# A change to a kernel

A Trainium2 kernel in raw Bass. Each change is traced through the code before it is run; then its result is given, and at the end why.

## The inputs

From the reference program:

~~~python
D_MODEL = 1024
BATCH = 1
SEQ = 512
DEPTH = 2
CHUNK = 64
HEAD_DIM = 64
ROPE_THETA = 10000.0
RMS_EPS = 1e-6
A_Q_HEADS = 8
A_KV_HEADS = 2
A_WINDOW = 128
A_WINDOW_CHUNKS = A_WINDOW // CHUNK
B_HEADS = 4
B_LEFT_CHUNKS = 8
REL_CLIP = 128
C_HEADS = 4
C_BLOCK = 128
D_FF = 2816
CONV_WIDTH = 3
A_Q = A_Q_HEADS * HEAD_DIM
A_KV = A_KV_HEADS * HEAD_DIM
B_HD = B_HEADS * HEAD_DIM
C_HD = C_HEADS * HEAD_DIM
IN_SPLITS = [A_Q, A_KV, A_KV, B_HD, B_HD, B_HD, C_HD, C_HD, C_HD, C_HEADS]
N_IN = sum(IN_SPLITS)
N_BRANCH = 3
kernel_name = "hybrid_gated_swa_chunkrel_fox_convglu"
_drawn_inputs = setup_inputs
def setup_inputs(seed: int = 0) -> dict:
    key = jax.random.key(seed)
    ks = jax.random.split(key, 20)
    f32 = jnp.float32
    def nrm(k, shape, scale):
        return jax.random.normal(k, shape, f32) * scale
    L = DEPTH
    return {
        "x": nrm(ks[0], (BATCH, SEQ, D_MODEL), 1.0),
        "norm1_g": 1.0 + nrm(ks[1], (L, D_MODEL), 0.02),
        "w_in": nrm(ks[2], (L, D_MODEL, N_IN), D_MODEL ** -0.5),
        "b_f": 3.0 + nrm(ks[3], (L, C_HEADS), 0.5),
        "sinks": nrm(ks[4], (L, A_Q_HEADS), 0.5),
        "rel_bias": nrm(ks[5], (L, B_HEADS, 2 * REL_CLIP + 1), 0.1),
        "w_gate": nrm(ks[6], (L, D_MODEL, N_BRANCH * D_MODEL), D_MODEL ** -0.5),
        "b_gate": nrm(ks[7], (L, N_BRANCH * D_MODEL), 0.02),
        "w_br_a": nrm(ks[8], (L, A_Q, D_MODEL), A_Q ** -0.5),
        "w_br_b": nrm(ks[9], (L, B_HD, D_MODEL), B_HD ** -0.5),
        "w_br_c": nrm(ks[10], (L, C_HD, D_MODEL), C_HD ** -0.5),
        "w_out": nrm(ks[11], (L, D_MODEL, D_MODEL), D_MODEL ** -0.5),
        "norm2_g": 1.0 + nrm(ks[12], (L, D_MODEL), 0.02),
        "w_up": nrm(ks[13], (L, D_MODEL, 2 * D_FF), D_MODEL ** -0.5),
        "conv_w": nrm(ks[14], (L, CONV_WIDTH, 2 * D_FF), CONV_WIDTH ** -0.5),
        "conv_b": nrm(ks[15], (L, 2 * D_FF), 0.02),
        "w_down": nrm(ks[16], (L, D_FF, D_MODEL), D_FF ** -0.5),
        "final_g": 1.0 + nrm(ks[17], (D_MODEL,), 0.02),
    }
def setup_inputs(seed=0):
    import zlib
    import numpy as np
    out = dict(_drawn_inputs(seed))
    spreads = {}
    factors = {'norm1_g': 5.404,
     'sinks': 8.0,
     'rel_bias': 6.722,
     'b_gate': 8.0,
     'norm2_g': 2.786,
     'final_g': 2.873}
    for name, (base, spread) in spreads.items():
        noise = np.random.default_rng([zlib.crc32(name.encode()), seed]).standard_normal(out[name].shape)
        drawn = base * np.exp(spread * noise) if base else spread * noise
        out[name] = __import__('jax').numpy.asarray(drawn.astype(out[name].dtype))
    for name, factor in factors.items():
        out[name] = (out[name] * factor).astype(out[name].dtype)
    return out
~~~

## The kernel

This version passes the check below. Parts that the changes do not touch are left out, as marked.

~~~python
from contextlib import ExitStack
import concourse.bass as bass
import numpy as np
from concourse import mybir
F32 = mybir.dt.float32
F32R = mybir.dt.float32r
ACT = mybir.ActivationFunctionType
ALU = mybir.AluOpType
P = 128
L = 2
S = 512
D = 1024
C = D // P
T = S // P
HD = 64
Q_SCALE = HD ** -0.5
# ... lines 17 to 22 left out
HALVES = (12, 10)
# ... lines 24 to 31 left out
WIN = [("win", i) for i in range(18)]
GATES = [u for b in range(3) for p in range(C // 2)
         for u in (("gate", b, 2 * p), ("gate", b, 2 * p + 1), ("proj", b, p))]
WOUT = [("wout", m) for m in range(C)]
MIX = WIN + GATES + WOUT
NMIX = len(MIX)
NUP = 2 * FF
NDOWN = 2 * 2 * C
UNITS = NMIX + NUP + NDOWN
PROJ_K = (A_PAIRS, B_PAIRS, C_PAIRS)
PROJ_K0 = (0, A_PAIRS, A_PAIRS + B_PAIRS)
Q_WIN = {0: 0, 1: 1, 2: 2, 3: 3, 6: 4, 7: 5, 12: 6, 13: 7}
K_WIN = {4: 0, 8: 1, 9: 2, 14: 3, 15: 4}
V_WIN = {5: 0, 10: 1, 11: 2, 16: 3, 17: 4}
ROPE = [0, 1, 2, 3, 4]
V_AT = {7: 0, 12: 1, 13: 2, 18: 3, 19: 4}
AUG_AT = 15
REL_AT = 14
F_AT = (3, 2)
MEAN_AT = (1, 0)
CHUNK = 64
CHUNKS = S // CHUNK
A_STEPS = [(g, c) for g in range(A_PAIRS // 2) for c in range(CHUNKS)]
NA = len(A_STEPS)
STEPS = A_STEPS + [(p, t, s) for p in range(A_PAIRS, PAIRS) for t in range(T) for s in range(2)]
NSTEP = len(STEPS)
# ... lines 58 to 64 stand in the diff
QK_UNIT = 6
BURSTS = [4 * b + 3 for b in range(NA // 4)] + [NA + 8 * b + 7 for b in range(B_PAIRS + C_PAIRS)]
def steps_per_unit():
    last_a = NA + PV
    done = [0 if u < 6 else min(last_a, round(last_a * (u - 6) / 13)) for u in range(20)]
    done += [last_a + min(NSTEP - NA, round((NSTEP - NA) * (u - 19) / 24)) for u in range(20, NMIX)]
    first = [0] + done[:-1]
    return [b - a for a, b in zip(first, done)], first
N_STEPS, STEP0 = steps_per_unit()
def groups_of_mixer():
    ahead, inside, g = {}, {}, 0
    for u, unit in enumerate(MIX):
        ahead[u] = []
        if V_AT.get(u, 0) > 0:
            ahead[u].append(("v", V_AT[u], g))
            g += 1
        if u == AUG_AT:
            ahead[u] += [("aug", 0, g), ("aug", 1, g + 1)]
            g += 2
        n = 2 if unit[0] == "proj" else 1
        inside[u] = list(range(g, g + n))
        g += n
    return ahead, inside, g
AHEAD, INSIDE, GMIX = groups_of_mixer()
NBANK = 4
assert GMIX % NBANK == 0 and NMIX % SPL == 0 and NUP % RAW == 0 and NDOWN % RAW == 0
def const_array():
# ... lines 92 to 98 left out
    spread1 = np.zeros((P, 2))
    for f in range(4):
        for part in range(2):
            spread1[32 * f + 2 + part, 0] = spread1[32 * f + part, 1] = 1.0
    parts["spread1"] = spread1
    parts["own_rows"] = np.arange(P)[:, None] // 32 == np.arange(4)[None, :]
    parts["own_half"] = np.arange(P)[:, None] // HD == np.arange(2)[None, :]
    parts["eps"] = np.full((P, 1), EPS)
    return np.concatenate([parts[n] for n in CONST_AT], 1).astype(np.float32)
CONST_AT, CONST_COLS = {}, 0
for _name, _n in (("ident", P), ("mean", P), ("mask_b", P), ("mask_c", S),
                  ("spread1", 2), ("own_rows", 4), ("own_half", 2), ("eps", 1)):
    CONST_AT[_name] = (CONST_COLS, _n)
    CONST_COLS += _n
def spread_array():
    spread = np.zeros((4, 2, 2, P), np.float32)
    for f in range(4):
        for part in range(2):
            spread[f, 0, part, 32 * f + part] = 1.0
            spread[f, 1, part, 32 * f + 2 + part] = -1.0
    return spread.reshape(4, 4 * P)
def rotary_table():
    inv = np.float32(10000.0) ** (-np.arange(0, HD, 2, dtype=np.float32) / np.float32(HD))
    ang = np.arange(S, dtype=np.float32)[None, :] * inv.astype(np.float32)[:, None]
    rows = np.tile(ang, (P // (HD // 2), 1)).astype(np.float64)
# ... lines 124 to 130 stand in the diff
    return max(0, c - 1) * CHUNK
def turned_at(step):
    if step < NA:
        return STEPS[step][1] * P
    return sum(width(i) for i in range(NA + (step - NA) // 8 * 8 + step % 2, step, 2))
TURNED = max(turned_at(i) + width(i) for i in range(NSTEP))
def unit_cols(u):
    return PROJ_K[u[1]] * 2 * P if u[0] == "proj" else SLOT
def raw_slot(n):
    return n % RAW if n < NMIX else (n - NMIX) % RAW
RAW_PER_LAYER = [sum(1 for n in range(UNITS) if raw_slot(n) == s) for s in range(RAW)]
RAW_AT_FFN = [sum(1 for n in range(NMIX) if raw_slot(n) == s) for s in range(RAW)]
class Signal:
    def __init__(self, sem, per_layer, head=0):
        self.sem, self.per_layer, self.head = sem, per_layer, head
    def at(self, layer, n):
        return layer * self.per_layer + (n + 1 + self.head)
def build(nc, A):
    with ExitStack() as ctx:
        def sb(name, shape, dt=F32):
            return ctx.enter_context(nc.sbuf_tensor(name, shape, dt))
        def ps(name):
            return ctx.enter_context(nc.psum_tensor(name, [P, S], F32))
        def sem(name):
            return ctx.enter_context(nc.semaphore(name))
        def signal(name, per_layer, head=0):
# ... lines 157 to 159 left out
        act2 = sb("act2", [P, HALVES[0], 2, S], F32R)
# ... lines 161 to 182 left out
        spread1, own_rows, own_half, eps = const("spread1"), const("own_rows"), const("own_half"), const("eps")
# ... lines 184 to 187 left out
        wf = sb("wf", [P, C, 4])
        wf_st = sb("wf_st", [P, C, 36], F32R)
        wf_hi, wf_lo = wf_st[:, :, 0:4], wf_st[:, :, 32:36]
        stat = sb("stat", [P, 2, T])
        mx = sb("mx", [P, 8])
        nmx = sb("nmx", [P, 8])
        sums = sb("sums", [P, 8])
        sink_e = sb("sink_e", [P, 8])
        rsum = sb("rsum", [P, 8])
        nsink = sb("nsink", [P, 4])
        hi_f = hg[:, 0].bitcast(F32)
        x_in = q[:, :, :].rearrange("p c s -> p (c s)").rearrange("p (t d) -> p t d", t=T)
        out_st = x_in
        spread_in = v[0:4, 0].rearrange("p t d -> p (t d)")
        sq = [probT[:, i, 0:S] for i in range(2)]
        ssum = prob[2]
        f_lin, f_aux, f_min, f_cum = prob[0], prob[1], prob[2], probT[:, 0, 0:S]
        y_sum = [[prob[t][:, :] for t in range(T)], [rel[:, t, :] for t in range(T)]]
        y_gained = [out_st[:, t, 0:S] for t in range(T)]
        gain_row, junk = tab[:, :, :].rearrange("p i s -> p (i s)"), tmp[0][:, :]
        rot, vt = tmp, tmp[1]
        q_st = [act2[:, p] for p in range(PAIRS)]
        f_part = [act2[0:4, PAIRS - 1, i, :] for i in range(2)]
        acc = [q[:, m, :] for m in range(6)] + [k[:, 0, :], v[:, 0].rearrange("p t d -> p (t d)")]
        MERGED_AT = [0, 1, 2, 3, 4, 5, 8, 9]
# ... lines 213 to 222 stand in the diff
        def k_st(kc, s):
            return act2[:, PAIRS + 2 * (kc % 2) + s]
        HP = S + 2
        pads = q[:, :, :].rearrange("p c s -> p (c s)")[:, 0:4 * HP].rearrange("p (i s) -> p i s", i=4)
        hpad = [[pads[:, 2 * i + j, :] for j in range(2)] for i in range(2)]
        cv = [[k[:, 2 * i + j, :] for j in range(2)] for i in range(2)]
        th = [v[:, j].rearrange("p t d -> p (t d)") for j in range(2)]
        bank = [ps(f"dense{i}") for i in range(NBANK)]
        bank_s = [ps("scores0"), ps("scores1")]
        bank_t = ps("turned")
        bank_y = ps("branch")
        bank_r = [bank_s[0], bank_s[1], bank_t, bank_y]
        raw_in = [sem(f"raw_in{i}") for i in range(RAW)]
        warm = sem("warm")
        late_in = sem("late_in")
        half_in = sem("half_in")
        half_hi = sem("half_hi")
        half_lo = sem("half_lo")
        gains_in = sem("gains_in")
        const_in = sem("const_in")
        x_in_s = [sem(f"x_in{i}") for i in range(C // 2)]
        tab_in = sem("tab_in")
        small_in = sem("small_in")
        wf_in = sem("wf_in")
        relrow_in = sem("relrow_in")
# ... lines 248 to 269 left out
        qk_hi = signal("qk_hi", QK_AT[GROUPS])
        qk_lo = signal("qk_lo", QK_AT[GROUPS])
# ... lines 272 to 283 left out
        scores = signal("scores", NSTEP, 1)
# ... lines 285 to 345 left out
        for n_, u_ in enumerate(MIX):
            for kind_, c_, g_ in AHEAD[n_]:
                freed[g_] = ({"v": v_done, "aug": aug}[kind_], c_)
            for i_, g_ in enumerate(INSIDE[n_]):
                if u_[0] == "win":
                    freed[g_] = (rope_cos, u_[1]) if u_[1] in ROPE else (qkv, u_[1])
                elif u_[0] == "gate":
                    freed[g_] = (gate_x, u_[1] * C + u_[2])
                elif u_[0] == "proj":
# ... lines 355 to 362 left out
        def down_order(half):
            u = 0
            for m4 in range(0, C, 4):
                for part in range(2):
                    for m in range(m4, m4 + 4):
                        yield u, m, part
                        u += 1
        @block.sync
        def _(sp):
# ... lines 372 to 402 left out
            def load_down(l, half):
                cols = HALVES[half] // 2 * P
                for u, m, part in down_order(half):
# ... lines 406 to 408 left out
                    sp.dma_start(raw[:, s, 0:cols], A[f"w_down{half}"][l, 2 * m + part]).then_inc(raw_in[s], 16)
            def load_layer_head(l):
                sp.wait_ge(scores.sem, scores.at(l, -1))
# ... lines 412 to 459 left out
        def _(pe):
            mm = nc.tensor.matmul
            pe.sem_inc(used.sem, used.head)
            pe.sem_inc(turned.sem, turned.head)
            pe.sem_inc(pv.sem, pv.head)
            pe.sem_inc(scores.sem, scores.head)
            pe.sem_inc(v_turn.sem, v_turn.head)
            def split_mm(out, col, s, xhi, xlo, start, stop, m=P):
                a, b = whi[:, s, col:col + m], wlo[:, s, col:col + m]
                mm(out, a, xhi, start=start, stop=False)
                mm(out, a, xlo, start=False, stop=False)
                return mm(out, b, xhi, start=False, stop=stop)
            def bank_free(l, g):
                if g < NBANK:
                    pe.wait_ge(h_new.sem, h_new.at(l, g - NBANK))
                else:
                    sig, e = freed[g - NBANK]
                    pe.wait_ge(sig.sem, sig.at(l, e))
            def mean_squares(l, e):
                pe.wait_ge(ssum_done.sem, ssum_done.at(l, e * C - 1))
                mm(bank_t[:, :], mean, ssum[:, :], start=True, stop=True).then_inc(ms.sem, 1)
            def scores_free(l, i):
                if 0 <= i - 2 < NA:
                    pe.wait_ge(s_exp.sem, s_exp.at(l, i - 2))
                else:
                    pe.wait_ge(s_max.sem, s_max.at(l, i - 2))
            def step_scores_a(l, i):
                g, c = STEPS[i]
# ... lines 488 to 500 stand in the diff
                p, t, s = STEPS[i]
                w = width(i)
                scores_free(l, i)
                kc = p - 3
                k0 = 0
                forget = p >= A_PAIRS + B_PAIRS
                if s == 0 and t == 0:
                    pe.wait_ge(qk_lo.sem, qk_lo.at(l, QK_AT[p - 1] - 1))
                    if forget:
                        pe.wait_ge(aug.sem, aug.at(l, 1))
                b = bank_s[i % 2]
                n = w
                a, kk = q_st[p][:, s, t * P:(t + 1) * P], k_st(kc, s)
                mm(b[:, 0:n], a, kk[:, 0, k0:k0 + n], start=True, stop=False)
                last = mm(b[:, 0:n], a, kk[:, 1, k0:k0 + n], start=False, stop=not forget)
                if forget:
                    f = 2 * (p - A_PAIRS - B_PAIRS) + s
                    last = mm(b[:, 0:n], fq[:, f, t * P:(t + 1) * P], fk[:, 0:n], start=False, stop=True)
                last.then_inc(scores.sem, 1)
            def step_turn(l, i):
                pe.wait_ge(s_norm.sem, s_norm.at(l, i))
                pe.wait_ge(p_t.sem, p_t.at(l, i - 1))
                if i == 0:
                    pe.wait_ge(v_done.sem, v_done.at(l, 0))
                for j in range(width(i) // P):
# ... lines 526 to 528 left out
            def chunks_pv(l, b):
# ... lines 530 to 532 left out
                for c in range(4 * (b % 2), 4 * (b % 2) + 4):
                    k0 = window(c)
                    keys = v_odd[:, k0 // P, :] if k0 % P else v[:, 0, k0 // P, :]
                    for s in range(2):
                        r = slice(s * HD, (s + 1) * HD)
                        last = mm(pair(bank_y[r, :])[:, :, c % 4 * CHUNK:(c % 4 + 1) * CHUNK], keys[:, r],
                                  pair(probT[:, s, c * P:(c + 1) * P]), start=True, stop=True)
                last.then_inc(pv.sem, 1)
            def pair_pv(l, p):
# ... lines 542 to 545 left out
                for t in range(T):
                    i = BURSTS[p] - 7 + 2 * t
                    nk, at = width(i) // P, turned_at(i)
                    for j in range(nk):
                        for s in range(2):
                            last = mm(bank_y[s * HD:(s + 1) * HD, t * P:(t + 1) * P],
                                      v[:, vc, t + 1 - nk + j, s * HD:(s + 1) * HD],
# ... lines 553 to 570 left out
            def ahead(l, n):
                if n == F_AT[l]:
                    pe.wait_ge(wf_lo_s.sem, wf_lo_s.at(l, 0))
                    pe.wait_ge(rms.sem, rms.at(l, 0))
                    for c in range(C):
                        if c > 0:
                            mm(bank_t[0:4, :], wf_hi[:, c, :], hg[:, 1, c, :], start=False, stop=False)
                        last = mm(bank_t[0:36, :], wf_st[:, c, :], hg[:, 0, c, :], start=c == 0, stop=c == C - 1)
                        if c == 0:
                            mm(bank_t[0:4, :], wf_hi[:, c, :], hg[:, 1, c, :], start=False, stop=False)
                    last.then_inc(f_ps.sem, 1)
                if V_AT.get(n) == 0:
                    pe.wait_ge(f_x.sem, f_x.at(l, 2))
                    pe.wait_ge(qkv.sem, qkv.at(l, 5))
                    for j in range(CHUNKS // 2 - 1):
                        nc.tensor.transpose(bank_y[:, j * P:(j + 1) * P],
                                            vt[:, CHUNK + j * P:CHUNK + (j + 1) * P], ident[:, :])
                    turn_v(l, 0, bank_t).then_inc(v_turn.sem, 1)
                for kind, c, g in AHEAD[n]:
                    bank_free(l, g)
                    if kind == "v":
                        last = turn_v(l, c, bank[g % 4])
                        last.then_inc(v_turn.sem, 1)
                    else:
                        pe.wait_ge(spread_r, 1)
                        pe.wait_ge(f_lo.sem, f_lo.at(l, 0))
                        mm(bank[g % 4][:, :], spread[:, c, 0, :], f_part[0], start=True, stop=False)
                        mm(bank[g % 4][:, :], spread[:, c, 1, :], f_part[1], start=False, stop=True).then_inc(group.sem, 1)
            def mixer_tiles(u):
                if u[0] in ("win", "gate"):
                    return [(0, c * P, hg[:, 0, c, :], hg[:, 1, c, :], c == 0, c == C - 1) for c in range(C)]
                if u[0] == "wout":
                    return [(0, c * P, act2[:, MERGED_AT[c], 0, :], act2[:, MERGED_AT[c], 1, :], c == 0, c == C - 1)
                            for c in range(C)]
                n, c0 = PROJ_K[u[1]], PROJ_K0[u[1]]
                return [(i, c * 2 * P + i * P, act2[:, c0 + c, 0, :], act2[:, c0 + c, 1, :], c == 0, c == n - 1)
# ... lines 607 to 654 left out
            def down(l, half):
                nk = HALVES[half] // 2
                for u, m, part in down_order(half):
                    f = DOWN0[half] + u
                    pe.wait_ge(w_lo.sem, w_lo.at(l, NMIX + f))
                    if part == 0 and m < NBANK:
                        pe.wait_ge(hp.sem, hp.at(l, 2 * (PAIR0[half] + HALVES[half]) - NBANK + m))
                    elif part == 0:
                        done = (h_mid.sem, h_mid.at(l, m - NBANK)) if half == 0 else (h_new.sem, h_new.at(l, C + m - NBANK))
                        pe.wait_ge(*done)
                    for c in range(nk):
                        ch = part * nk + c
                        if m == 0:
                            pe.wait_ge(glu_lo.sem, glu_lo.at(l, PAIR0[half] + ch))
                        last = split_mm(bank[m % 4][:, :], c * P, f % SPL, act2[:, ch, 0, :], act2[:, ch, 1, :],
                                        part == 0 and c == 0, part == 1 and c == nk - 1)
# ... lines 671 to 678 left out
            def down_last(l):
                def tile(dh, g, t, last_g):
                    s = (DOWN0[1] + dh * LAST_GROUPS + g) % SPL
                    for c in range(2):
# ... lines 683 to 686 left out
                        a_hi, a_lo = act2[:, ch, 0, t * P:(t + 1) * P], act2[:, ch, 1, t * P:(t + 1) * P]
                        mm(bank[t][:, :], a_hi, a, start=ch == 0, stop=False)
                        mm(bank[t][:, :], a_hi, b, start=False, stop=False)
                        last = mm(bank[t][:, :], a_lo, a, start=False, stop=last_g and c == 1)
# ... lines 691 to 724 left out
            for _ in range(WARM):
                mm(bank_t[0:36, 0:2 * P], zeros[:, 0:36], zeros[:, 0:2 * P], start=True, stop=True)
# ... lines 727 to 744 left out
        def _(act):
            fn = nc.scalar.activation
            act.sem_inc(p_t.sem, p_t.head)
            act.sem_inc(gate_t.sem, gate_t.head)
            def split_hi(l, n, s, r, arrived, cols):
                act.wait_ge(raw_in[r], arrived)
                act.wait_ge(used.sem, used.at(l, n - SPL))
                fn(whi[:, s, 0:cols], raw[:, r, 0:cols], ACT.Copy).then_inc(w_hi.sem, 1)
# ... lines 753 to 756 left out
            def gained_hi(m, row, ready):
                act.wait_ge(h_new.sem, ready)
                fn(hg[:, 0, m, :], h[:, m, :], ACT.Copy, scale=gain(row, m)).then_inc(hg_hi.sem, 1)
            def square(m, ready, free_sq):
# ... lines 761 to 763 left out
                fn(sq[m % 2][:, :], h[:, m, :], ACT.Square).then_inc(sq_done.sem, 1)
# ... lines 765 to 772 left out
            def root(l, e):
                act.wait_ge(ms.sem, ms.at(l, e))
                fn(rt[:, :], bank_t[:, :], ACT.Sqrt, bias=eps).then_inc(rms.sem, 1)
# ... lines 776 to 779 left out
            fn(sums[:, 1:2], sums[:, 0:1], ACT.Square)
            def first_hi(c):
                act.wait_ge(x_in_s[c // 2], 16)
                fn(hg[:, 0, c, :], h[:, c, :], ACT.Copy, scale=gain(0, c)).then_inc(hg_hi.sem, 1)
            def first_square(c):
                if c >= 2:
                    act.wait_ge(ssum_done.sem, c - 1)
                to = ssum if c == 0 else sq[c % 2]
                fn(to[:, :], h[:, c, :], ACT.Square).then_inc(sq_done.sem, 1)
            act.wait_ge(half_in, 16)
            fn(whi[:, 0, 0:SLOT // 2], raw[:, 0, 0:SLOT // 2], ACT.Copy).then_inc(half_hi, 1)
            act.wait_ge(gains_in, 16)
            for c in range(C):
                first_hi(c)
                if c == 0:
                    act.dma_start(h[:, 6:8, :], A["x"][:, 6:8, :]).then_inc(x_in_s[3], 16)
                if c == 1:
                    act.wait_ge(raw_in[0], 16)
                    fn(whi[:, 0, SLOT // 2:SLOT], raw[:, 0, SLOT // 2:SLOT], ACT.Copy).then_inc(w_hi.sem, 1)
            act.dma_start(conv[:, :], A["conv"]).then_inc(late_in, 16)
            act.dma_start(spread_in, A["spread"]).then_inc(late_in, 16)
            def forget_abs(l):
                act.wait_ge(small_in, 16 * l + 16)
                act.wait_ge(f_x.sem, f_x.at(l, 2))
                fn(f_aux[0:4, :], f_lin[0:4, :], ACT.Abs, bias=small[0:4, 3 * C + 8:3 * C + 9]).then_inc(f_abs.sem, 1)
            def forget_exp(l):
                act.wait_ge(f_abs.sem, f_abs.at(l, 0))
                fn(f_aux[0:4, :], f_aux[0:4, :], ACT.Exp, scale=-1.0).then_inc(f_exp.sem, 1)
            def forget_log(l):
                act.wait_ge(f_exp.sem, f_exp.at(l, 0))
                fn(f_aux[0:4, :], f_aux[0:4, :], ACT.Ln, bias=1.0).then_inc(f_log.sem, 1)
            def forget_hi(l):
                act.wait_ge(f_sum.sem, f_sum.at(l, 0))
                fn(f_part[0], f_cum[0:4, :], ACT.Copy).then_inc(f_hi.sem, 1)
            def split_qk_hi(l, item):
                kind, c, s, to = item
                unit = {v: u for u, v in (Q_WIN if kind[0] == "q" else K_WIN).items()}[c]
# ... lines 817 to 825 stand in the diff
                    fn(k_st(c, s)[to * HD:(to + 1) * HD, 0, :], k[r, c, :], ACT.Copy).then_inc(qk_hi.sem, 1)
            def step_exp_a(l, i):
                _, c = STEPS[i]
                r, w = 2 * (i % 4), P if c > 0 else CHUNK
                act.wait_ge(turned.sem, turned.at(l, i - NPROB))
                act.wait_ge(s_neg.sem, s_neg.at(l, i))
                for s in range(2):
                    last = fn(prob[i % NPROB][:, s * P:s * P + w], bank_s[i % 2][:, s * P:s * P + w], ACT.Exp,
                              bias=nmx[:, r + s:r + s + 1], accum_out=sums[:, r + s:r + s + 1])
                act.wait_ge(s_sink.sem, s_sink.at(l, i))
                fn(sink_e[:, r:r + 2], sink_e[:, r:r + 2], ACT.Exp).then_inc(s_exp.sem, 1)
            def step_exp(l, i):
                if i < NA:
                    return step_exp_a(l, i)
                p, _, s = STEPS[i]
                w, r = width(i), i % 4
                act.wait_ge(s_neg.sem, s_neg.at(l, i))
                fn(prob[i % NPROB][:, 0:w], prob[i % NPROB][:, 0:w], ACT.Exp, bias=nmx[:, r:r + 1],
                   accum_out=sums[:, r:r + 1]).then_inc(s_exp.sem, 1)
            def step_copy(l, i):
                w, at = width(i), turned_at(i)
                act.wait_ge(turned.sem, turned.at(l, i))
                if i < NA:
                    if i % 4 == 0:
                        act.wait_ge(pv.sem, pv.at(l, max(-1, i // 4 - 2)))
                    fn(probT[:, :, at:at + P], pair(bank_t[:, 0:w]), ACT.Copy).then_inc(p_t.sem, 1)
# ... lines 852 to 854 left out
                fn(probT[:, i % 2, at:at + w], bank_t[:, 0:w], ACT.Copy).then_inc(p_t.sem, 1)
            def branch_hi(l, p):
                act.wait_ge(pv.sem, pv.at(l, p))
                if p < A_PAIRS:
                    fn(branch_a(p, 0), pair(bank_y[:, :]), ACT.Copy).then_inc(y_hi.sem, 1)
                    return
                fn(act2[:, p, 0, :], bank_y[:, :], ACT.Copy).then_inc(y_hi.sem, 1)
# ... lines 862 to 870 left out
            def rotate(l, n):
# ... lines 872 to 875 left out
                scale = Q_SCALE if n in Q_WIN else 1.0
                for r in range(4):
                    src, sign = (r + 1, -scale) if r % 2 == 0 else (r - 1, scale)
                    last = fn(rot[n % 2][32 * r:32 * r + 32, :], bank[g % 4][32 * src:32 * src + 32, :], ACT.Copy, scale=sign)
                last.then_inc(rotated.sem, 1)
            def merged_hi(l, m):
                act.wait_ge(summed.sem, summed.at(l, 2 * C + m))
                fn(act2[:, MERGED_AT[m], 0, :], acc[m], ACT.Copy, scale=0.5).then_inc(m_hi.sem, 1)
            def after(l, n):
# ... lines 885 to 887 left out
                if u[0] == "gate":
# ... lines 889 to 893 left out
                    fn(t[:, :], t[:, :], ACT.Tanh, scale=0.5, bias=gate_b[:, e:e + 1]).then_inc(gate_t.sem, 1)
# ... lines 895 to 900 left out
            def conv_tap2(l, i, jj, pair):
                act.wait_ge(hp.sem, hp.at(l, 2 * pair + i))
                act.wait_ge(glu_lo.sem, glu_lo.at(l, pair - 2))
                fn(cv[i][jj], hpad[i][jj][:, 2:HP], ACT.Identity, scale=cpar(l, i * FF + pair, 2),
                   bias=cpar(l, i * FF + pair, 3)).then_inc(tap2.sem, 1)
            def up_pair(l, half, j, jj, before):
                f, pair = UP0[half] + 2 * j, PAIR0[half] + j
                if not (half == 0 and isinstance(j, int) and j == 0):
                    split_hi_ffn(l, f, 2 * jj, SLOT)
                if before:
                    conv_tap2(l, 0, 1 - jj, pair - 1)
# ... lines 912 to 914 left out
            def gated(l, half, j, jj):
                pair = PAIR0[half] + j
                conv_tap2(l, 1, jj, pair)
                act.wait_ge(tap0.sem, tap0.at(l, 2 * pair))
                fn(th[jj], cv[0][jj], ACT.Tanh, scale=0.5).then_inc(tanh.sem, 1)
                act.wait_ge(glu.sem, glu.at(l, pair))
                fn(act2[:, dsl(j, 1), 0, :].rearrange("p c s -> p (c s)"), th[jj], ACT.Copy).then_inc(glu_hi.sem, 1)
            def down_last(l, last):
                for u in range(LAST_UNITS):
# ... lines 924 to 929 left out
                    if u == 2:
                        fn(stat[:, 1, 0:1], eps, ACT.Sqrt)
                    if u in (3, LAST_GROUPS + 2):
# ... lines 933 to 935 left out
                        for t in range(T):
                            act.wait_ge(fin_tr, dh * T + t + 1)
                            fn(y_sum[dh][t], bank_r[t][:, :], ACT.Copy).then_inc(fin_res, 1)
                    if u == LAST_GROUPS + 1:
                        for t in range(T):
# ... lines 941 to 943 left out
                            fn(junk, y_sum[0][t], ACT.Square, accum_out=mx[:, t:t + 1]).then_inc(fin_sq, 1)
            for l in range(L):
                for n in range(NMIX):
                    if n + 1 == NMIX:
                        split_hi_ffn(l, 0, 0, SLOT)
                    elif l > 0 or n not in (1, 2):
                        split_hi_mixer(l, n + 1)
                    if l == 0 and n == 0:
# ... lines 952 to 956 left out
                        fn(stat[:, 1, 0:1], eps, ACT.Sqrt)
                    if n == 0:
                        act.wait_ge(wf_in, 16 * l + 16)
                        act.wait_ge(wf_zero, 2)
                        fn(wf_hi, wf[:, :, :], ACT.Copy).then_inc(wf_hi_s.sem, 1)
# ... lines 962 to 978 left out
                    if n == QK_UNIT:
                        for item in SPLIT_QK[0]:
# ... lines 981 to 985 left out
                for half in range(2):
                    last = HALVES[half] - 1
                    if half == 0:
                        fn(stat[:, 1, 0:1], eps, ACT.Sqrt)
# ... lines 990 to 1001 left out
                    for u, m, part in down_order(half):
# ... lines 1003 to 1010 left out
                        done = [done[1], m if part == 1 else None]
# ... lines 1012 to 1016 left out
            def final_out(t):
                act.wait_ge(fin_rec, t + 1)
                fn(out_st[:, t, 0:S], y_gained[t], ACT.Copy, scale=stat[:, 1, t:t + 1]).then_inc(o_fin_a, 1)
            act.wait_ge(fin_bias, 1)
            act.wait_ge(fin_yg, T)
            for t in range(T):
                act.wait_ge(fin_sum, T + t + 1)
                fn(junk, y_sum[1][t], ACT.Square, accum_out=nmx[:, t:t + 1]).then_inc(fin_sq, 1)
                act.wait_ge(fin_sq, T + t + 1)
                fn(stat[:, 0, t:t + 1], nmx[:, t:t + 1], ACT.Sqrt, scale=1.0 / D,
# ... lines 1027 to 1031 left out
        def _(dve):
# ... lines 1033 to 1040 left out
            def split_lo(l, n, s, r, cols):
                dve.wait_ge(w_hi.sem, w_hi.at(l, n))
                ve.tensor_tensor(wlo[:, s, 0:cols], raw[:, r, 0:cols], whi[:, s, 0:cols].bitcast(F32),
                                 ALU.subtract).then_inc(w_lo.sem, 1)
# ... lines 1045 to 1048 left out
            ve.tensor_tensor(wlo[:, 0, 0:SLOT // 2], raw[:, 0, 0:SLOT // 2], whi[:, 0, 0:SLOT // 2].bitcast(F32),
                             ALU.subtract).then_inc(half_lo, 1)
            dve.wait_ge(gains_in, 16)
            for c in range(C):
                dve.wait_ge(x_in_s[c // 2], 16)
                dve.wait_ge(hg_hi.sem, c + 1)
                ve.scalar_tensor_tensor(out=hg[:, 1, c, :], in0=h[:, c, :], scalar=gain(0, c), in1=hi_f[:, c, :],
                                        op0=ALU.mult, op1=ALU.subtract).then_inc(hg_lo.sem, 1)
                if c == 1:
                    dve.wait_ge(w_hi.sem, w_hi.at(0, 0))
                    ve.tensor_tensor(wlo[:, 0, SLOT // 2:SLOT], raw[:, 0, SLOT // 2:SLOT],
                                     whi[:, 0, SLOT // 2:SLOT].bitcast(F32), ALU.subtract).then_inc(w_lo.sem, 1)
# ... lines 1061 to 1064 left out
            def norm_lo(l, e, m, row):
                dve.wait_ge(hg_hi.sem, hg_hi.at(l, e))
                ve.scalar_tensor_tensor(out=hg[:, 1, m, :], in0=h[:, m, :], scalar=gain(row, m), in1=hi_f[:, m, :],
                                        op0=ALU.mult, op1=ALU.subtract).then_inc(hg_lo.sem, 1)
# ... lines 1069 to 1071 left out
            def scale_tables(l):
                dve.wait_ge(rt_done.sem, rt_done.at(l, 0))
                dve.wait_ge(tab_in, 16 * l + 16)
                for i in range(2):
                    ve.tensor_tensor(tab[:, i, :], tab[:, i, :], rt[:, :], ALU.mult).then_inc(tab_r.sem, 1)
                dve.wait_ge(tab_r.sem, tab_r.at(l, 1))
            def forget_x(l):
                dve.wait_ge(f_ps.sem, f_ps.at(l, 0))
                ve.tensor_tensor(f_aux[0:4, :], bank_t[32:36, :], rt[32:36, :], ALU.mult).then_inc(f_x.sem, 1)
                ve.tensor_tensor(f_lin[0:4, :], bank_t[0:4, :], rt[0:4, :], ALU.mult).then_inc(f_x.sem, 1)
                dve.wait_ge(f_x.sem, f_x.at(l, 1))
                ve.tensor_tensor(f_lin[0:4, :], f_lin[0:4, :], f_aux[0:4, :], ALU.add).then_inc(f_x.sem, 1)
            def forget_sum(l):
                dve.wait_ge(f_abs.sem, f_abs.at(l, 0))
                dve.wait_ge(small_in, 16 * l + 16)
                ve.tensor_scalar(f_min[0:4, :], f_lin[0:4, :], small[0:4, 3 * C + 8:3 * C + 9], 0.0,
                                 ALU.add, ALU.min).then_inc(f_mn.sem, 1)
                dve.wait_ge(f_mn.sem, f_mn.at(l, 0))
                dve.wait_ge(f_log.sem, f_log.at(l, 0))
                ve.tensor_tensor_scan(f_cum[0:4, :], f_min[0:4, :], f_aux[0:4, :], 0.0,
                                      ALU.add, ALU.subtract).then_inc(f_sum.sem, 1)
            def mask_rel(l):
                dve.wait_ge(relrow_in, 16 * l + 16)
                for i in range(4):
                    ve.tensor_tensor(rel[:, i, S - P:S], rel[:, i, S - P:S], mask_b, ALU.add).then_inc(rel_m.sem, 1)
            def forget_lo(l):
                dve.wait_ge(f_hi.sem, f_hi.at(l, 0))
                ve.tensor_tensor(f_part[1], f_cum[0:4, :], f_part[0].bitcast(F32), ALU.subtract).then_inc(f_lo.sem, 1)
            def split_qk_lo(l, n, item):
                kind, c, s, to = item
# ... lines 1102 to 1113 stand in the diff
                                     ALU.subtract).then_inc(qk_lo.sem, 1)
                else:
                    ve.tensor_tensor(k_st(c, s)[to * HD:(to + 1) * HD, 1, :], k[r, c, :],
                                     k_st(c, s)[r, 0, :].bitcast(F32), ALU.subtract).then_inc(qk_lo.sem, 1)
            def step_max_a(l, i):
                g, c = STEPS[i]
                r, w = 2 * (i % 4), P if c > 0 else CHUNK
                if i == 0:
                    dve.wait_ge(small_in, 16 * l + 16)
                    ve.tensor_scalar(nsink[:, :], small[:, 3 * C:3 * C + 4], -1.0, None, ALU.mult).then_inc(sink_n.sem, 1)
                    dve.wait_ge(sink_n.sem, sink_n.at(l, 0))
                if c == 0:
                    wait_alone(dve, "dve", turned.sem, turned.at(l, i - NPROB))
                    ve.memset(pair(prob[i % NPROB][:, 0:2 * P])[:, :, CHUNK:P], 0.0)
                dve.wait_ge(scores.sem, scores.at(l, i))
                ve.tensor_reduce(mx[:, r:r + 2], pair(bank_s[i % 2][:, 0:2 * P])[:, :, 0:w], mybir.AxisListType.X,
                                 ALU.max, negate=True).then_inc(s_max.sem, 1)
                dve.wait_ge(s_max.sem, s_max.at(l, i))
                ve.tensor_tensor(nmx[:, r:r + 2], mx[:, r:r + 2], nsink[:, 2 * g:2 * g + 2],
                                 ALU.min).then_inc(s_neg.sem, 1)
                dve.wait_ge(s_neg.sem, s_neg.at(l, i))
                ve.tensor_tensor(sink_e[:, r:r + 2], nmx[:, r:r + 2], nsink[:, 2 * g:2 * g + 2],
                                 ALU.subtract).then_inc(s_sink.sem, 1)
            def step_max(l, i):
                if i < NA:
# ... lines 1139 to 1147 left out
                dve.wait_ge(scores.sem, scores.at(l, i))
                wait_alone(dve, "dve", turned.sem, turned.at(l, i - NPROB))
                ve.tensor_tensor_reduce(out=prob[i % NPROB][:, 0:w], in0=bank_s[i % 2][:, 0:w], in1=bias, scale=1.0,
# ... lines 1151 to 1153 left out
                ve.tensor_scalar(nmx[:, r:r + 1], mx[:, r:r + 1], -1.0, None, ALU.mult).then_inc(s_neg.sem, 1)
            def step_norm_a(l, i):
# ... lines 1156 to 1161 left out
                both = pair(prob[i % NPROB][:, 0:2 * P])
                ve.tensor_tensor(both, both, rsum[:, r:r + 2].unsqueeze(2).to_broadcast([P, 2, P]),
                                 ALU.mult).then_inc(s_norm.sem, 1)
            def step_norm(l, i):
# ... lines 1166 to 1172 left out
                ve.tensor_scalar(prob[i % NPROB][:, 0:w], prob[i % NPROB][:, 0:w], rsum[:, r:r + 1], None,
                                 ALU.mult).then_inc(s_norm.sem, 1)
            def branch_lo(l, p):
                dve.wait_ge(y_hi.sem, y_hi.at(l, p))
                if p < A_PAIRS:
                    ve.tensor_tensor(branch_a(p, 1), pair(bank_y[:, :]), branch_a(p, 0).bitcast(F32),
                                     ALU.subtract).then_inc(y_lo.sem, 1)
                    return
                ve.tensor_tensor(act2[:, p, 1, :], bank_y[:, :], act2[:, p, 0, :].bitcast(F32),
                                 ALU.subtract).then_inc(y_lo.sem, 1)
            def attention_step(l, i):
# ... lines 1184 to 1189 left out
                for item in qk_items(i - 1):
                    p = (i - 1) // 8 + 1
                    split_qk_lo(l, QK_AT[p] + SPLIT_QK[p].index(item), item)
            def ahead(l, n):
# ... lines 1194 to 1200 left out
                for kind, c, g in AHEAD[n]:
                    if kind == "v":
                        dve.wait_ge(v_turn.sem, v_turn.at(l, c))
                        ve.tensor_copy(v[:, c].rearrange("p t d -> p (t d)"), bank[g % 4][:, :]).then_inc(v_done.sem, 1)
                    else:
                        dve.wait_ge(group.sem, group.at(l, c))
                        if c == 0:
                            for f in range(4):
                                last = ve.tensor_scalar(fq[:, f, :], bank[g % 4][:, :], spread1[:, 0:1],
                                                        own_rows[:, f:f + 1], ALU.add, ALU.mult)
# ... lines 1211 to 1213 left out
            def after(l, n):
# ... lines 1215 to 1220 left out
                if u[0] == "win":
                    i = u[1]
                    if i in ROPE:
                        scale = Q_SCALE if i in Q_WIN else 1.0
                        dst = q[:, Q_WIN[i], :] if i in Q_WIN else k[:, K_WIN[i], :]
                        dve.wait_ge(rotated.sem, rotated.at(l, i))
                        ve.scalar_tensor_tensor(out=dst, in0=b[:, :], scalar=scale, in1=tab[:, 0, :],
                                                op0=ALU.mult, op1=ALU.mult).then_inc(rope_cos.sem, 1)
                        turned_half = rot[i % 2][:, :]
                        ve.tensor_tensor(turned_half, turned_half, tab[:, 1, :], ALU.mult).then_inc(rope_sin.sem, 1)
# ... lines 1231 to 1233 left out
                    elif i in Q_WIN:
                        ve.scalar_tensor_tensor(out=q[:, Q_WIN[i], :], in0=b[:, :], scalar=Q_SCALE, in1=rt[:, :],
                                                op0=ALU.mult, op1=ALU.mult).then_inc(qkv.sem, 1)
                    elif i in K_WIN:
                        ve.tensor_tensor(k[:, K_WIN[i], :], b[:, :], rt[:, :], ALU.mult).then_inc(qkv.sem, 1)
                    else:
                        dve.wait_ge(v_turn.sem, v_turn.at(l, V_WIN[i] - 1))
                        ve.tensor_tensor(vt[:, :], b[:, :], rt[:, :], ALU.mult).then_inc(qkv.sem, 1)
                elif u[0] == "gate":
                    ve.tensor_tensor(tmp[u[2] % 2][:, :], b[:, :], rt[:, :], ALU.mult).then_inc(gate_x.sem, 1)
                elif u[0] == "proj":
                    for i in range(2):
# ... lines 1246 to 1254 left out
                        if u[1] == 0:
                            ve.scalar_tensor_tensor(out=acc[m], in0=t[:, :], scalar=1.0, in1=bi[:, :],
                                                    op0=ALU.add, op1=ALU.mult).then_inc(summed.sem, 1)
                        else:
                            ve.scalar_tensor_tensor(out=t[:, :], in0=t[:, :], scalar=1.0, in1=bi[:, :],
                                                    op0=ALU.add, op1=ALU.mult).then_inc(prod.sem, 1)
                            dve.wait_ge(prod.sem, prod.at(l, e - C))
                            ve.tensor_tensor(acc[m], acc[m], t[:, :], ALU.add).then_inc(summed.sem, 1)
                    if u[1] == 2:
                        for m in (2 * u[2], 2 * u[2] + 1):
                            dve.wait_ge(m_hi.sem, m_hi.at(l, m))
                            ve.scalar_tensor_tensor(out=act2[:, MERGED_AT[m], 1, :], in0=acc[m], scalar=0.5,
                                                    in1=act2[:, MERGED_AT[m], 0, :].bitcast(F32),
                                                    op0=ALU.mult, op1=ALU.subtract).then_inc(m_lo.sem, 1)
# ... lines 1269 to 1273 left out
            def hp_evac(l, half, i, j, jj):
                dve.wait_ge(used.sem, used.at(l, NMIX + UP0[half] + 2 * j + i))
                ve.tensor_tensor(hpad[i][jj][:, 2:HP], bank[2 * jj + i][:, :], rt[:, :], ALU.mult).then_inc(hp.sem, 1)
            def taps(l, half, i, j, jj):
                pair = PAIR0[half] + j
                e = 2 * pair + i
                dve.wait_ge(tap2.sem, tap2.at(l, e))
                ve.scalar_tensor_tensor(out=cv[i][jj], in0=hpad[i][jj][:, 1:HP - 1], scalar=cpar(l, i * FF + pair, 1),
                                        in1=cv[i][jj], op0=ALU.mult, op1=ALU.add).then_inc(tap1.sem, 1)
                dve.wait_ge(tap1.sem, tap1.at(l, e))
                ve.scalar_tensor_tensor(out=cv[i][jj], in0=hpad[i][jj][:, 0:S], scalar=cpar(l, i * FF + pair, 0),
                                        in1=cv[i][jj], op0=ALU.mult, op1=ALU.add).then_inc(tap0.sem, 1)
            def gated(l, half, j, jj):
                pair = PAIR0[half] + j
                taps(l, half, 1, j, jj)
                dve.wait_ge(tanh.sem, tanh.at(l, pair))
                ve.scalar_tensor_tensor(out=th[jj], in0=th[jj], scalar=1.0, in1=cv[0][jj],
                                        op0=ALU.add, op1=ALU.mult).then_inc(silu.sem, 1)
                dve.wait_ge(silu.sem, silu.at(l, pair))
                dve.wait_ge(tap0.sem, tap0.at(l, 2 * pair + 1))
                ve.scalar_tensor_tensor(out=th[jj], in0=th[jj], scalar=0.5, in1=cv[1][jj],
                                        op0=ALU.mult, op1=ALU.mult).then_inc(glu.sem, 1)
            def gated_lo(l, half, j, jj):
                pair = PAIR0[half] + j
                dve.wait_ge(glu_hi.sem, glu_hi.at(l, pair))
                to = act2[:, dsl(j, 1), :, :].rearrange("p c i s -> p (c i) s")
                ve.tensor_tensor(to[:, 1, :], th[jj], to[:, 0, :].bitcast(F32), ALU.subtract).then_inc(glu_lo.sem, 1)
# ... lines 1301 to 1306 left out
            def up_pair(l, half, j, jj, before, before2):
# ... lines 1308 to 1312 left out
                elif before and half == 0:
# ... lines 1314 to 1319 left out
                elif half == 1:
# ... lines 1321 to 1329 left out
            def down_last(l, last):
# ... lines 1331 to 1351 left out
                ve.tensor_scalar(sums[:, 0:T], mx[:, 0:T], 1.0 / D, eps, ALU.mult, ALU.add).then_inc(fin_bias, 1)
            def halve_gate_bias(l):
                dve.wait_ge(small_in, 16 * l + 16)
                ve.tensor_scalar(gate_b[:, :], small[:, 0:3 * C], 0.5, None, ALU.mult).then_inc(half_b.sem, 1)
            for l in range(L):
                for n in range(NMIX):
                    if n + 1 == NMIX:
                        split_lo_ffn(l, 0, 0, SLOT)
                    elif l > 0 or n not in (1, 2):
# ... lines 1361 to 1368 left out
                    if n == 0:
                        dve.wait_ge(wf_hi_s.sem, wf_hi_s.at(l, 0))
                        ve.tensor_tensor(wf_lo, wf[:, :, :], wf_hi.bitcast(F32),
                                         ALU.subtract).then_inc(wf_lo_s.sem, 1)
# ... lines 1373 to 1395 left out
                    if n == QK_UNIT:
                        for i, item in enumerate(SPLIT_QK[0]):
# ... lines 1398 to 1403 left out
                for half in range(2):
# ... lines 1405 to 1414 left out
                    for u, m, part in down_order(half):
# ... lines 1416 to 1427 left out
                        done = m if part == 1 else None
# ... lines 1429 to 1433 left out
            def final_out(t):
# ... lines 1435 to 1437 left out
                ve.scalar_tensor_tensor(out=out_st[:, t, S:2 * S], in0=y_sum[1][t], scalar=stat[:, 1, t:t + 1],
                                        in1=gain_row[:, S:2 * S], op0=ALU.mult, op1=ALU.mult).then_inc(o_fin_v, 1)
# ... lines 1440 to 1447 left out
        def _(pool):
# ... lines 1449 to 1469 left out
            for t in range(T):
                pool.wait_ge(fin_sum, t + 1)
                nc.gpsimd.tensor_tensor(y_gained[t], y_sum[0][t], gain_row[:, 0:S], ALU.mult).then_inc(fin_yg, 1)
def kernel(**inputs):
# ... lines 1474 to 1483 left out
    small[:, :, 3 * C:3 * C + 4] = np.broadcast_to(sinks, (L, 2, HD, 4)).reshape(L, P, 4)
# ... lines 1485 to 1492 left out
    heads = [h * HD + i for p in range(A_PAIRS) for h in (p, p + A_PAIRS) for i in range(HD)]
# ... lines 1494 to 1498 left out
    last = a["w_down"][L - 1, HALVES[0] * P:].reshape(LAST_GROUPS, 2, P, 2, S)
    last = last.transpose(3, 0, 2, 1, 4).reshape(LAST_UNITS, P, 2 * S)
# ... lines 1501 to 1513 left out
    for name, x in arrays.items():
        arrays[name] = np.ascontiguousarray(x)
        aps[name] = nc.dram_tensor(f"in_{name}", x.shape, F32, kind="ExternalInput").ap()
    aps["out"] = nc.dram_tensor("out_0", (1, S, D), F32, kind="ExternalOutput").ap()
# ... lines 1518 to 1520 left out
~~~

## The check

Each version is built for the chip and then run in the instruction-level simulator with its race detector on. The run must end, and the outputs must be finite and agree with the reference within bounds. A version can fail by a data race, a semaphore race, a deadlock, NaN or inf, wrong values, a read of memory that it has not written, or a refusal by the build. The simulator fills memory that was never written with NaN and refuses most reads of bytes that still belong to an earlier tile.

## Change 1, to the kernel above

~~~diff
--- before.py
+++ after.py
@@ -58,7 +58,9 @@
 GROUPS = NSTEP // 8
 TURN, PV = 3, 4
 NPROB = TURN + 1
-SPLIT_QK = [[("qa", 0, 0, 0), ("qa", 1, 0, 0), ("ka", 0, 0, 0), ("ka", 0, 1, 0)], [("qa", 2, 0, 0), ("qa", 3, 0, 0)]]
+SPLIT_QK = [[("qa", c, s, s) for c in range(2) for s in range(2)]
+            + [("k", 0, s, to) for s in range(2) for to in (s, 1 - s)],
+            [("qa", c, s, s) for c in range(2, 4) for s in range(2)]]
 SPLIT_QK += [[("q", p, s, s) for s in range(2)] + [("k", p - 3, s, to) for s in range(2) for to in (s, 1 - s)]
              for p in range(A_PAIRS, PAIRS)]
 QK_AT = [sum(len(x) for x in SPLIT_QK[:p]) for p in range(GROUPS + 1)]
@@ -124,7 +126,7 @@
     return np.stack([np.cos(rows), np.sin(rows)], 1).astype(np.float32)
 def qk_items(i):
     p, j = i // 8 + 1, i % 8
-    return SPLIT_QK[p][j:j + 1] if p < GROUPS else []
+    return SPLIT_QK[p][j:j + 1] if 0 < p < GROUPS else []
 def width(step):
     return 2 * P if step < NA else (STEPS[step][1] + 1) * P
 def window(c):
@@ -213,10 +215,10 @@
         def pair(x):
             return x.rearrange("p (i n) -> p i n", i=2)
         ka_st = act2[:, PAIRS:PAIRS + 2]
-        def qa_st(g, part):
-            return act2[:, 2 * g + part].rearrange("p i n -> p (i n)")
-        def qa_rows(p, part):
-            return qa_st(p // 2, part).rearrange("p (c i n) -> p c i n", i=2, n=CHUNK)[:, :, p % 2, :]
+        def qa_st(g, s):
+            return act2[:, 2 * g + s].rearrange("p i n -> p (i n)")
+        def qa_rows(p, s, r):
+            return qa_st(p // 2, s).rearrange("p (c i n) -> p c i n", i=2, n=CHUNK)[r, :, p % 2, :]
         def branch_a(b, part):
             at = b % 2 * (S // 2)
             return act2[:, b // 2 * 2:b // 2 * 2 + 2, part, at:at + S // 2]
@@ -488,13 +490,12 @@
                 scores_free(l, i)
                 if c == 0:
                     pe.wait_ge(qk_lo.sem, qk_lo.at(l, QK_AT[g + 1] - 1))
-                b = pair(bank_s[i % 2][:, 0:2 * P])
                 k0 = window(c)
-                q_hi, q_lo = [qa_st(g, part)[:, c * P:(c + 1) * P] for part in range(2)]
-                k_hi, k_lo = [ka_st[:, :, part, k0:k0 + P] for part in range(2)]
-                mm(b, q_hi, k_hi, start=True, stop=False)
-                mm(b, q_hi, k_lo, start=False, stop=False)
-                mm(b, q_lo, k_hi, start=False, stop=True).then_inc(scores.sem, 1)
+                for s in range(2):
+                    b, a = bank_s[i % 2][:, s * P:(s + 1) * P], qa_st(g, s)[:, c * P:(c + 1) * P]
+                    mm(b, a, ka_st[:, s, 0, k0:k0 + P], start=True, stop=False)
+                    last = mm(b, a, ka_st[:, s, 1, k0:k0 + P], start=False, stop=True)
+                last.then_inc(scores.sem, 1)
             def step_scores(l, i):
                 if i < NA:
                     return step_scores_a(l, i)
@@ -817,9 +818,8 @@
                 act.wait_ge(qkv.sem, qkv.at(l, unit))
                 r = slice(s * HD, (s + 1) * HD)
                 if kind == "qa":
-                    fn(qa_rows(c, 0), q[:, c, :].rearrange("p (c n) -> p c n", n=CHUNK), ACT.Copy).then_inc(qk_hi.sem, 1)
-                elif kind == "ka":
-                    fn(ka_st[:, s, 0, :], k[:, 0, :], ACT.Copy, scale=own_half[:, s:s + 1]).then_inc(qk_hi.sem, 1)
+                    fn(qa_rows(c, s, r), q[r, c, :].rearrange("p (c n) -> p c n", n=CHUNK),
+                       ACT.Copy).then_inc(qk_hi.sem, 1)
                 elif kind == "q":
                     fn(q_st[c][r, s, :], q[r, c, :], ACT.Copy).then_inc(qk_hi.sem, 1)
                 else:
@@ -1102,12 +1102,9 @@
                 r = slice(s * HD, (s + 1) * HD)
                 dve.wait_ge(qk_hi.sem, qk_hi.at(l, n))
                 if kind == "qa":
-                    ve.tensor_tensor(qa_rows(c, 1), q[:, c, :].rearrange("p (c n) -> p c n", n=CHUNK),
-                                     qa_rows(c, 0).bitcast(F32), ALU.subtract).then_inc(qk_lo.sem, 1)
-                elif kind == "ka":
-                    ve.scalar_tensor_tensor(out=ka_st[:, s, 1, :], in0=k[:, 0, :], scalar=own_half[:, s:s + 1],
-                                            in1=ka_st[:, s, 0, :].bitcast(F32),
-                                            op0=ALU.mult, op1=ALU.subtract).then_inc(qk_lo.sem, 1)
+                    other = slice((1 - s) * HD, (2 - s) * HD)
+                    ve.tensor_tensor(qa_rows(c, s, other), q[r, c, :].rearrange("p (c n) -> p c n", n=CHUNK),
+                                     qa_rows(c, s, r).bitcast(F32), ALU.subtract).then_inc(qk_lo.sem, 1)
                 elif kind == "q":
                     other = slice((1 - s) * HD, (2 - s) * HD)
                     ve.tensor_tensor(q_st[c][other, s, :], q[r, c, :], q_st[c][r, s, :].bitcast(F32),
~~~

### Trace

1. Hunks in order.
- `SPLIT_QK`: group 0 goes from 4 items to 8 (4 "qa", 4 "k"), group 1 from 2 to 4. This shifts `QK_AT` and the counts of semaphores `qk_hi` and `qk_lo`.
- `qk_items`: adds the lower bound `0 < p`.
- `qa_st` and `qa_rows`: act2 slots 2g and 2g+1 are indexed by head half `s` instead of hi/lo part; a row slice `r` is added.
- `step_scores_a`: three 256-column matmuls become two 128-column matmuls for each `s`, in `bank_s[i % 2]`.
- `split_qk_hi` (ACT): "qa" copies one half of the rows; "ka" goes, and "k" for c=0 falls to the existing `k_st` branch.
- `split_qk_lo` (DVE): the lo of half `s` goes to the other 64 rows; "ka" goes.

2. Item counts. A_PAIRS is 4, since branch A has 8 heads in pairs; B and C have 2 pairs each, so PAIRS = 8. NA = 2 * 8 = 16, NSTEP = 16 + 4*4*2 = 48 and GROUPS = 6. SPLIT_QK has 2 + 4 = 6 lists, of lengths 8, 4, 6, 6, 6, 6. QK_AT = 0, 8, 12, 18, 24, 30, 36. `qk_hi` and `qk_lo` are created with `QK_AT[GROUPS]` = 36 per layer, so layer 1 starts at the right offset.
The PE wait at c == 0 is `qk_lo.at(l, QK_AT[g + 1] - 1)`: item 7 for g=0 and item 11 for g=1, the last item of each list. For p=4 the wait uses `QK_AT[p - 1] - 1` = QK_AT[3]-1 = 17, the last item of list 2, which holds p=4. The counts agree.

3. Can an item be issued twice or never? DVE calls `qk_items(i - 1)`. At i=0 the argument is -1, so p = -1//8+1 = 0 and j = 7. With 8 items in list 0, j=7 would now hit an item already done at QK_UNIT; `if 0 < p < GROUPS` returns [].
At i=1..4 on DVE the argument is 0..3, p=1, and the four items of list 1 come out; j=4..7 give empty slices. List 2 comes from arguments 8..13. List 0 is done by `for item in SPLIT_QK[0]` on both engines at n == QK_UNIT. `SPLIT_QK[p].index(item)` is exact since all tuples of a list differ. The ACT call inside its step loop is left out; the same helper serves it if it uses it.

4. Are the source tiles ready? The ACT wait is `qkv.at(l, unit)`. `kind[0] == "q"` takes "qa" to Q_WIN, giving units 0 to 3 for c=0..3; ("k", 0, ..) inverts K_WIN to unit 4. These units are at most 4, and list 0 runs at n=6. List 1 needs units 2 and 3. Group 1 scores start at step 8, long after the list 1 items at steps 0 to 4. No engine waits backwards: ACT waits for qkv, DVE for `qk_hi.at(l, n)`, PE for qk_lo. No cycle appears.

5. Are all 128 contraction rows written? For item ("qa", 0, 0, 0), r = 0:64. ACT writes `qa_rows(0, 0, r)`: slot 0 flattened to 1024 columns, viewed as 8 chunks x 2 x 64, rows 0:64, i=0. DVE writes `other` = 64:128 of the same columns with q - q_hi. For c=1 the same happens with i=1, so columns i=0 and i=1 of all 8 chunks are filled. For s=1, slot 1 gets hi in rows 64:128 and lo in rows 0:64. For c=2,3 the slots are 2 and 3.
The keys: `k_st(0, s)` is `act2[:, PAIRS + s]`, the same bytes as `ka_st[:, s]`. Items to = s and to = 1-s write rows s*64.. and the other half, plane 0 by ACT and plane 1 by DVE. So both planes of slots 8 and 9 have all 128 rows before the PE wait passes. No unwritten row remains.

6. Does the DVE lo of a key read valid data? It reads `k_st(c, s)[r, 0, :]`, rows r, plane 0. Item order is to = s first, so that hi exists by the time of to = 1-s; `qk_hi.at(l, n)` covers every earlier ACT item. This closes for items 4 to 7: (s=0,to=0), (0,1), (1,1), (1,0).

7. The arithmetic. For s=0, `a` has q_hi in rows 0:64 and q_lo in rows 64:128; plane 0 has k_hi of half 0 in both halves. The first matmul gives q_hi·k_hi + q_lo·k_hi, the second q_hi·k_lo + q_lo·k_lo. The sum is the full product, one small term more than before. Half s of pair p is head p or p+4 by `for h in (p, p + A_PAIRS)`; 8 query heads over 2 key heads give heads 0-3 to key half 0 and 4-7 to half 1. `k[r, 0, :]` with r of s is that half. Output rows are i*64+n and columns s*128 + key, as `pair(bank_s...)` in step_max_a reads and as `nsink[:, 2 * g:2 * g + 2]` expects.

8. Does start=True for s=1 harm s=0 in the same bank? The Trainium skill's PSUM page says that `first_mm` clears the bits of the whole bank on the written quadrants, not the data, and harms a group still open. Here s=0 has both its matmuls issued before s=1 starts, and matmuls complete in program order. Columns 0:128 keep their sums. The clear closes with no lost value. The increment rides on the last matmul, after which DVE and ACT may read all 256 columns; the single `scores` increment per step is kept.

9. The last trip and a middle trip. At c=7, k0 = 6*64 = 384 and keys 384:512 stay inside 512; columns 896:1024 are inside the slot. At c=4, k0=192, columns 512:640. At c=0, k0=0, keys 0:128 are all present and only 0:64 are used by w = CHUNK.

10. Write-after-read on act2. Could `branch_a(0, ...)` overwrite queries still needed? It writes slots 0:2 at columns 0:256 of plane `part`, so chunks 0,1 for plane 0 and 4,5 for plane 1. The scores read both slots for each chunk, exactly as q_hi and q_lo were read before; the footprint per step is unchanged. branch_hi waits for `pv.at(l, p)`, and PE's order fixes which scores precede it; that loop is partly left out, but the diff alters neither order nor footprint.
Could p=5 keys overwrite slots 8 and 9? kc=2 maps there, with items for arguments 16 and later; the last A scores is step 15. List positions from group 2 on are unchanged.
Old contents of slots 0-3, 8 and 9 from the previous layer were read by down matmuls; ACT reaches these items only through qkv, hence after PE's group for this layer, and matmuls finish in order.

11. Write-after-read on q and k. `acc[m]` for 2,3 and `k[:, 0, :]` for m=6 are rewritten by DVE in proj units from 18 on. ACT's reads are ordered by DVE's earlier `qk_hi` wait, and DVE's own reads precede with qk_lo waited by PE. The later position of two list 1 items (steps 2, 3) is far ahead of that.

12. Operand legality. ACT: `q[r, c, :]` viewed [64, 8, 64] to a [64, 8, 64] output of step 128; shapes agree. DVE: in0 and in1 both start at s*64, so the two-input quadrant hazard of the Trainium skill's VectorE page does not arise; the output starts at the other 64. All are SBUF and F32R outputs with `bitcast(F32)` on the read back. Matmul: stationary 128x128 and moving 128x128, F32R, output within one bank. `own_half` loses these users, but its definition stays, so no name is missing.

13. Weighing: the riskiest new accesses are the stacked lo rows with the enlarged list 0; `qk_lo.at(l, QK_AT[g + 1] - 1)` closes the rows and `0 < p` closes the double issue. No fault was met in printed lines; the left-out ACT step loop is the remaining uncertainty. The forecast is a pass.

Verdict before the run: it passes the check (chance of passing: 92 in 100).

### Result

The version passed the check. It also gave the right result on a Trainium2 chip.

## Why change 1 passed

A near version failed with a data race:

~~~text
RaceCondition: Single-core race (core 0)
WRITE(act2) without proper synchronization with prior op READ(act2) which is PE instruction #234, but this WRITE is only synchronized with PE instructions through #221.
Prior Instruction I-1024 :  PE Matmult out=[dt.float32@scores1_set+128:[[512, 128], [1, 128]]] in=[dt.float32r@act2_set+9728:[[12288, 128], [1, 128]], dt.float32r@act2_set+1152:[[12288, 128], [1, 128]]] start_tensor_calc=False stop_tensor_calc=True tile_size=(128, 128) tile_position=(0, 0)  update:S[scores]++1
[cut]
~~~

From that version to this one:

~~~diff
--- before.py
+++ after.py
@@ -127,5 +127,5 @@
 def qk_items(i):
     p, j = i // 8 + 1, i % 8
-    return SPLIT_QK[p][j:j + 1] if p < GROUPS else []
+    return SPLIT_QK[p][j:j + 1] if 0 < p < GROUPS else []
 def width(step):
     return 2 * P if step < NA else (STEPS[step][1] + 1) * P
~~~

The case is decided by a rule of the code: each item is split once, before the matmuls that read it. DVE's step code calls `qk_items(i - 1)`, so at i = 0 the argument is -1, giving p = 0 and j = 7. Group 0 of `SPLIT_QK` now has 8 items, and `SPLIT_QK[0][7:8]` is `("k", 0, 1, 0)`, already done at `QK_UNIT`. The guard `0 < p < GROUPS` returns an empty list instead.

The near version lacks only the `0 <`. Its message names a PE read of `act2` at offset 9728 = 9·1024 + 512: slot 9, plane 1. The other operand, 1152 = 1024 + 128, is slot 1, chunk 1, and the output is `scores1` at 128. This is the last matmul of step 1, for s = 1: `ka_st[:, s, 1, k0:k0 + P]`. The writing instruction is cut off; likely it is the repeated `split_qk_lo`, which writes that plane through `k_st(c, s)[to * HD:(to + 1) * HD, 1, :]`. No wait there orders it after that matmul; the message gives its order with PE only through #221.

Before change 1, group 0 had four items, so `[7:8]` was empty and the missing lower bound did no harm. The repeat would rewrite equal values from unchanged `k`; the near version on a chip was not run.

The trace in hindsight. Step 3 decided it: it computed p = 0 and j = 7 at i = 0 and named the guard. Step 11 has one false number: "proj units from 18 on". `MIX` has 18 "win" units, so 18 and 19 are gates and the first proj is unit 20; the conclusion is unaffected. Steps 2, 5 and 10 take 8 pairs, which is left out of the print; the message's slots (9 as a key slot, 1 as a query slot) fit it. The ACT step loop, left open in steps 3 and 13, stays unseen; the pass shows that no race or wrong value came from it in the simulator. The correct chip result supports steps 7 and 8.

To carry over. When a list grows, evaluate every index helper that slices it at its first and out-of-range arguments: a negative step that used to give an empty slice can select a real item and repeat its write.
